# A change to a kernel

A Trainium2 kernel in Tile. Each change is traced through the code before it is run; then its result is given, and at the end why.

## The inputs

From the reference program:

~~~python
D_MODEL = 1024
BATCH = 1
SEQ = 256
DEPTH = 2
GRID_W = 64
CTX_LEN = 256
MIX_HALF = D_MODEL // 2
RET_HEADS = 4
RET_DV = MIX_HALF // RET_HEADS
RET_DK = RET_DV // 2
RET_DECAY_BASE = 5
GLA_HEADS = 4
GLA_DV = MIX_HALF // GLA_HEADS
GLA_DK = GLA_DV // 2
GLA_GATE_RANK = 16
GLA_GATE_TAU = 16.0
SCAN_CHUNK = 64
RET_QK = RET_HEADS * RET_DK
RET_V = RET_HEADS * RET_DV
GLA_QK = GLA_HEADS * GLA_DK
GLA_V = GLA_HEADS * GLA_DV
EVEN_SPLITS = (RET_QK, RET_QK, RET_V, RET_V, GLA_QK, GLA_QK, GLA_V, GLA_V, 2 * GLA_GATE_RANK)
EVEN_PROJ = 2 * RET_QK + 2 * RET_V + 2 * GLA_QK + 2 * GLA_V + 2 * GLA_GATE_RANK
ATT_HEAD_DIM = 64
ATT_Q_HEADS = D_MODEL // ATT_HEAD_DIM
ATT_GROUP = 4
ATT_KV_HEADS = ATT_Q_HEADS // ATT_GROUP
WINDOW = 128
ATT_BLOCK = 128
ATT_QW = ATT_Q_HEADS * ATT_HEAD_DIM
ATT_KVW = ATT_KV_HEADS * ATT_HEAD_DIM
ATT_PROJ = ATT_QW + 2 * ATT_KVW
ROPE_BASE = 10000.0
D_FF = 4 * D_MODEL
DEEPNORM_ALPHA = (2.0 * DEPTH) ** 0.25
LN_EPS = 1e-5
RMS_EPS = 1e-6
def setup_inputs(seed=0):
    out = dict(first_inputs(seed))
    for name, value in second_inputs(seed + 1).items():
        if name != "x":
            out[name + "_2"] = value
    return out
def setup_inputs(seed=0):
    import zlib
    import numpy as np
    out = dict(_drawn_inputs(seed))
    spreads = {}
    factors = {'ev_gla_gk_b': 8.0,
     'ev_gla_norm_g': 8.0,
     'od_sink': 8.0,
     'norm1_g_2': 4.004,
     'norm2_g_2': 7.382,
     'lb_logits_2': 7.178,
     'rec_out_g_2': 8.0,
     'q_norm_g_2': 8.0,
     'k_norm_g_2': 8.0,
     'idx_k_norm_g_2': 6.263,
     'idx_k_norm_b_2': 7.14,
     'attn_out_g_2': 8.0,
     'b_rg_2': 8.0,
     'b_re_2': 28.753}
    for name, (base, spread) in spreads.items():
        noise = np.random.default_rng([zlib.crc32(name.encode()), seed]).standard_normal(out[name].shape)
        drawn = base * np.exp(spread * noise) if base else spread * noise
        out[name] = __import__('jax').numpy.asarray(drawn.astype(out[name].dtype))
    for name, factor in factors.items():
        out[name] = (out[name] * factor).astype(out[name].dtype)
    return out
~~~

## The kernel

This version passes the check below. Parts that the changes do not touch are left out, as marked.

~~~python
import math
from contextlib import ExitStack
import numpy as np
import concourse.bass as bass
import concourse.tile as tile
from concourse import mybir
F32 = mybir.dt.float32
F32R = mybir.dt.float32r
BF = mybir.dt.bfloat16
I32 = mybir.dt.int32
AF = mybir.ActivationFunctionType
OP = mybir.AluOpType
AX = mybir.AxisListType
PS = bass.MemoryType.PSUM
DR = bass.MemoryType.DRAM
# ... lines 16 to 18 left out
def shape_constants():
# ... lines 20 to 58 left out
    for h in (64, 32, 16, 8, 4, 2, 1):
# ... lines 60 to 65 left out
        msk.append((base[:, None] == base[None, :]) & ~second[:, None] & second[None, :])
    msk.append(np.eye(128))
# ... lines 68 to 83 left out
    return {k: np.ascontiguousarray(v, dtype=f) for k, v in c.items()}
CONSTS = shape_constants()
COFF = {}
_o = 0
for _k, _v in CONSTS.items():
# ... lines 89 to 93 left out
def emit(tc, I, out, taps=None, stop=None):
# ... lines 95 to 97 left out
    def nm(p):
        cnt[0] += 1
        return f"{p}{cnt[0]}"
    pe, ve, ac, po, sy = nc.tensor, nc.vector, nc.scalar, nc.gpsimd, nc.sync
    cp = st.enter_context(tc.tile_pool(name="const", bufs=1))
    wr = st.enter_context(tc.tile_pool(name="wraw", bufs=5))
    wh = st.enter_context(tc.tile_pool(name="whi", bufs=4))
    wl = st.enter_context(tc.tile_pool(name="wlo", bufs=4))
    ps_st = st.enter_context(ExitStack())
    psum = {}
    def psum_tags(**tags):
        ps_st.pop_all().close()
        psum["pool"] = ps_st.enter_context(tc.tile_pool(name=nm("psum"), bufs=1, space=PS))
        psum["tags"] = tags
    def pst(tag, shape=(128, 512)):
        return psum["pool"].tile(list(shape), F32, name=nm(tag + "_"), tag=tag, bufs=psum["tags"][tag])
    dp = st.enter_context(tc.tile_pool(name="dram", bufs=1, space=DR))
    ap_ = st.enter_context(tc.tile_pool(name="act", bufs=1))
# ... lines 116 to 122 stand in the diff
        return ap_.tile(list(shape), dt, name=nm("e2_"), tag="e2", bufs=NB["e2"])
    def t1(dt=F32, shape=(128, 256)):
        return ap_.tile(list(shape), dt, name=nm("t1_"), tag="t1", bufs=NB["t1"])
    def t4(dt=F32, shape=(128, 1024)):
        return ap_.tile(list(shape), dt, name=nm("t4_"), tag="b4", bufs=NB["b4"])
    def sm(shape=(128, 16), dt=F32):
        return ap_.tile(list(shape), dt, name=nm("sm_"), tag="sm", bufs=NB["sm"])
# ... lines 130 to 134 left out
    CT = {}
    def cload(names, eng=None):
        for n in names:
            o, w = COFF[n]
            CT[n] = cp.tile([128, w], F32, name="c_" + n)
# ... lines 140 to 149 left out
    cload(["ident", "sel"])
    ident = CT["ident"]
    eps6 = cp.tile([128, 1], F32, name="eps6")
    eps5 = cp.tile([128, 1], F32, name="eps5")
    one = cp.tile([128, 1], F32, name="one")
# ... lines 155 to 157 left out
    mhalf = cp.tile([128, 8], F32, name="mhalf")
# ... lines 159 to 165 left out
    def act(o, i, fn, **k):
        return ac.activation(o, i, fn, **k)
    def split(src, hi, lo, heng=None, leng=None):
        if heng is ve:
            ve.tensor_copy(hi, src)
        else:
            act(hi, src, AF.Copy)
# ... lines 173 to 196 left out
    def h4(dt=F32R):
        return ap_.tile([128, 1024], dt, name=nm("h4_"), tag="b4", bufs=NB["b4"])
    class Opnd:
        def __init__(self, ntok, nk=8):
# ... lines 201 to 203 left out
            self.hi = [h4() for _ in range(g)]
            self.lo = [h4() for _ in range(g)]
# ... lines 206 to 218 left out
        pe.matmul(ps, ah, bh, start=start, stop=False)
        pe.matmul(ps, ah, bl, start=False, stop=False)
        pe.matmul(ps, al, bh, start=False, stop=stop)
    def gemm_f(w2d, c0, ncol, aT, ntok, evac, pairs=False):
        nm_ = ncol // 128
        ps = [mmps((128, ntok)) for _ in range(nm_)]
# ... lines 225 to 234 left out
    def mm_t(ps, aT, tsl, k, w, start, stop, cs=slice(None)):
# ... lines 236 to 239 left out
    def c128(c):
        return slice(c * 128, (c + 1) * 128)
    def gemm_t(w2d, c0, ncol, aT, toks, evac):
        ps = {t: mmps((128, ncol)) for t in toks}
        for half in range(2):
            w = wsplit(wload(kview(w2d, half * 4, 4, c0, ncol)))
            for t in toks:
                for k in range(4):
                    mm_t(ps[t], aT, c128(t), half * 4 + k, w[k], half == 0 and k == 0, half == 1 and k == 3)
                if half == 1:
                    evac(t, ps[t])
    crow = cp.tile([24, 128], F32, name="crow")
    ac.dma_start(crow[0:8], I["c"].rearrange("b (k p) -> (b k) p", p=128))
    ac.dma_start(crow[8:16], I["c_ctx"].rearrange("(k p) -> k p", p=128))
    ac.dma_start(crow[16:24], I["c_2"].rearrange("b (k p) -> (b k) p", p=128))
    csil = cp.tile([24, 128], F32, name="csil")
    act(csil, crow, AF.Silu)
    cps = xps((128, 24))
    pe.transpose(cps, csil, ident[:24, :24])
    cT1 = cp.tile([128, 8, 32], F32, name="cT1")
    cT2 = cp.tile([128, 8, 32], F32, name="cT2")
    po.memset(cT1, 0.0)
# ... lines 262 to 265 left out
    bcol = cp.tile([128, 3, 48], F32, name="bcol")
    for i in range(3):
        br = t1()[:48, :128]
        bsrc = I["b_mod"][i:i + 1] if i < 2 else I["b_ada_2"]
        ac.dma_start(br, bsrc.rearrange("i (j p) -> (i j) p", p=128))
        ps = xps((128, 48))
        pe.transpose(ps, br, ident[:48, :48])
        ve.tensor_copy(bcol[:, i], ps)
    selr = cp.tile([128, 2, 128], F32, name="selr")
    for r in range(2):
        po.tensor_copy(selr[:, r], CT["sel"][:, r:r + 1].to_broadcast([128, 128]))
# ... lines 277 to 283 stand in the diff
        for half in range(2):
            v = wload(kview(w2d, half * 4, 4, blk * 512, 512))
            for k in range(4):
                pe.matmul(ps[32 * k:32 * k + 32, :], cT[:, half * 4 + k, :], v[:, k, :], start=half == 0,
                          stop=half == 1, skip_group_check=True, tile_position=(0, 32 * k))
        ev = t2()
        act(ev, ps, AF.Copy)
        return ev
    def mods_col(i, blk, ev):
        n = MOD[i][3]
        ps = xps((128, 4, 2))
        for j in range(4):
            pe.matmul(ps[:, j], ev[:, j * 128:(j + 1) * 128], CT["sel"][:, 0:2], start=True, stop=True,
                      skip_group_check=True)
        for r in range(n):
            ve.tensor_tensor(cfm[i][:, r, blk * 4:blk * 4 + 4], ps[:, :, r], bcol[:, i, blk * 4:blk * 4 + 4], op=OP.add)
    def mods_row(i, blk, ev, r, dst):
        b1d = MOD[i][1][blk * 512:(blk + 1) * 512]
        bb = t2()
        po.dma_start(bb, bass.AP(tensor=b1d.tensor, offset=b1d.offset, ap=[[0, 128], [1, 512]]))
# ... lines 304 to 315 stand in the diff
    for s, nme in enumerate(("x", "ctx")):
        for a in range(2):
            t_ = t4()
            ac.dma_start(t_, I[nme][0, a * 128:(a + 1) * 128, :])
            xin.append(t_)
    def affine_split(ps, dst, k, nk, c0, n, sc, bi):
# ... lines 322 to 325 left out
        hi, lo = dst.span(k, nk, c0, c0 + n)
        split(hv, hi, lo, heng=ve)
    def transpose_in(srcs, dst, c0, sc, bi, ks=range(0, 8, 2)):
        for k in ks:
            ps = xps((128, 2, 256))
            for j in range(2):
                for a in range(2):
                    pe.transpose(ps[:, j, a * 128:(a + 1) * 128], srcs[a][:, (k + j) * 128:(k + j + 1) * 128], ident)
            affine_split(ps, dst, k, 2, c0, 256, sc, bi)
    W = I["ev_w_in"][0]
    TOK = (0, 1, 2, 3)
    vb = {}
    s1 = cp.tile([128, 2, 8], F32, name="s1_0")
    hT = Opnd(512)
    vps = {t: mmps() for t in TOK}
    for half in range(2):
        mods(0, half)
        mods(0, 2 + half)
        for r in (1, 0):
            ve.tensor_scalar_add(s1[:, r, 4 * half:4 * half + 4], cfm[0][:, r, 8 + 4 * half:12 + 4 * half], 1.0)
            transpose_in(xin[2 * r:2 * r + 2], hT, 256 * r, s1[:, r], vec(0, 0, r), ks=(4 * half, 4 * half + 2))
        w = wsplit(wload(kview(W, half * 4, 4, 2048, 512)))
        for t in TOK:
            for k in range(4):
                mm_t(vps[t], hT, c128(t), half * 4 + k, w[k], half == 0 and k == 0, half == 1 and k == 3)
    for t in TOK:
# ... lines 352 to 354 left out
        act(vb[t], vps[t], AF.Copy)
# ... lines 356 to 359 left out
    th = cp.tile([128, 8], F32, name="th")
    ac.dma_start(th, bass.AP(tensor=I["ev_ret_theta"].tensor, offset=I["ev_ret_theta"].offset, ap=[[0, 128], [1, 8]]))
    lg = cp.tile([128, 8], F32, name="lg")
    ex, u, mk, num = sm((128, 8)), sm((128, 8)), sm((128, 8)), sm((128, 8))
# ... lines 364 to 366 left out
    ve.tensor_scalar(mk, u, 1.0, None, op0=OP.is_equal)
# ... lines 368 to 373 left out
    qa, ka, qb, kb, va = {}, {}, {}, {}, {}
    def ev_f(dst_q, dst_k, sq, sk):
        big = {}
        def f(m, ps):
            if m % 2 == 0:
                big[0] = t4()
            d = big[0][:, (m % 2) * 512:(m % 2) * 512 + 512]
            if m < 2:
                dst_q[m] = d
                act(d, ps, AF.Copy, scale=sq)
            else:
                dst_k[m - 2] = d
                act(d, ps, AF.Copy, scale=sk)
        return f
    def ev_t(dst):
        big = {}
        def f(t, ps):
            if t % 2 == 0:
                big[0] = t4()
            dst[t] = big[0][:, (t % 2) * 512:(t % 2) * 512 + 512]
            act(dst[t], ps, AF.Copy)
        return f
    gate_dram = dp.tile([2, 512, 512], F32, name="gates")
    def ev_gate(i):
        def f(t, ps):
            g = e2()
            act(g, ps, AF.Tanh, scale=0.5)
            ve.scalar_tensor_tensor(g, g, 1.0, ps, op0=OP.add, op1=OP.mult)
# ... lines 402 to 413 stand in the diff
        if grow is not None:
            po.tensor_tensor(g.rearrange("p (a b) -> p a b", a=4), g.rearrange("p (a b) -> p a b", a=4),
# ... lines 416 to 426 stand in the diff
    def av_ps(A_x, A_c, v, head):
        o = xps((128, 4, 128))
        hs = slice(head * 128, (head + 1) * 128)
        for t in range(4):
            terms = []
            if t < 2:
                for sb in range(2):
                    terms.append((A_x[:, sb, t * 128:(t + 1) * 128], v[sb][:, hs]))
            for sb in range(2):
                terms.append((A_c[sb][:, t * 128:(t + 1) * 128], v[2 + sb][:, hs]))
            for j, (a_, b_) in enumerate(terms):
# ... lines 438 to 441 left out
    lraw = t1(F32, (128, 8, 32))
    sy.dma_start(lraw, kview(W, 0, 8, 3072, 32))
    lrh = t1(F32R, (128, 8, 32))
    lrl = t1(F32R, (128, 8, 32))
    split(lraw, lrh, lrl)
    ps = xps()
    for k in range(8):
        mm3(ps[:32, :], lrh[:, k], lrl[:, k], hT[k][0], hT[k][1], k == 0, k == 7)
    act(lrT[:32, :], ps[:32, :], AF.Copy)
# ... lines 451 to 455 left out
    la = []
    for t in range(4):
# ... lines 458 to 462 left out
        ve.tensor_scalar(mn, zp, 0.0, None, op0=OP.min)
        ve.scalar_tensor_tensor(nab, mn, 2.0, zp, op0=OP.mult, op1=OP.subtract)
        act(nab, nab, AF.Exp)
        act(nab, nab, AF.Ln, bias=one)
# ... lines 467 to 478 stand in the diff
        for d in range(2):
            G = CT["gla_f" if d == 0 else "gla_b"]
            qI, kI = t2(), t2()
            qL, kL, qX, kX = t1(), t1(), t1(), t1()
# ... lines 483 to 485 left out
            for c in (2, 3, 0, 1):
                ps = xps()
                pe.matmul(ps[:, :384], la[c][:, d * 256 + blk * 128:d * 256 + blk * 128 + 128], G, start=True, stop=True)
                E = t2()
                act(E[:, :384], ps[:, :384], AF.Exp)
                act(E[:, 384:], ps[:, :128], AF.Exp, scale=-1.0)
                ve.tensor_mul(qI[:, c128(c)], q[:, c128(c)], E[:, 0:128])
                ve.tensor_mul(kI[:, c128(c)], k[:, c128(c)], E[:, 384:])
                Es[c] = E
            for s in range(2):
                cl, ce = 2 * s + later, 2 * s + early
                po.tensor_mul(qL[:, c128(s)], q[:, c128(cl)], Es[cl][:, 128:256])
                po.tensor_mul(kL[:, c128(s)], k[:, c128(ce)], Es[ce][:, 256:384])
            near, far = early, later
            po.tensor_mul(qX[:, c128(near)], q[:, c128(near)], Es[near][:, 128:256])
            ve.tensor_scalar(qX[:, c128(far)], qL[:, c128(0)], Es[near][:, 128 + el:129 + el], None, op0=OP.mult)
            po.tensor_mul(kX[:, c128(later)], k[:, c128(2 + later)], Es[2 + later][:, 256:384])
            ve.tensor_scalar(kX[:, c128(early)], kL[:, c128(1)], Es[2 + later][:, 128 + el:129 + el], None, op0=OP.mult)
            V.append((qI, kI, qL, kL, qX, kX))
        for hd in range(2):
            head = 2 * blk + hd
# ... lines 507 to 513 left out
            for sb in range(2):
                m(pc[sb][:, 0:256], fkX[pr, c128(sb)], fqX[pr, :], True, False)
                m(pc[sb][:, 0:256], bkX[pr, c128(sb)], bqX[pr, :], False, True)
            for sb in range(2):
                for s in range(2):
                    tgt = pc[sb][:, 256:512] if s else px[:, sb, :]
                    c = 2 * s + sb
                    m(tgt[:, c128(sb)], fkI[pr, c128(c)], fqI[pr, c128(c)])
                    if sb == 0:
                        m(tgt[:, c128(1)], fkL[pr, c128(s)], fqL[pr, c128(s)])
                    else:
                        m(tgt[:, c128(0)], bkL[pr, c128(s)], bqL[pr, c128(s)])
                    m(pb[:, c, :], bkI[pr, c128(c)], bqI[pr, c128(c)])
            Ac = [t2(), t2()]
            Ax = t2((F32), (128, 2, 256))
            for sb in range(2):
                act(Ac[sb], pc[sb], AF.Copy)
            act(Ax, px, AF.Copy)
            for sb in range(2):
# ... lines 533 to 542 stand in the diff
        for hd in range(2):
            head = 2 * blk + hd
            pr = slice(64 * hd, 64 * hd + 64)
            lf, lb = lg[:, head:head + 1], lg[:, 4 + head:5 + head]
# ... lines 547 to 560 left out
            for sb in range(2):
                pc = xps()
                pe.matmul(pc, ka[blk][pr, 256 + 128 * sb:384 + 128 * sb], qa[blk][pr, :], start=True, stop=True)
                ve.tensor_mul(Ac[sb][:, :256], pc[:, :256], DX[:, sb, :])
                ve.tensor_mul(Ac[sb][:, 256:], pc[:, 256:], DI[:, sb, :])
            px = xps((128, 2, 256))
            for sb in range(2):
# ... lines 568 to 574 stand in the diff
    prow = cp.tile([64, 128], F32, name="prow")
    ac.dma_start(prow[0:32], I["ln_g"].rearrange("i j (k p) -> (i j k) p", p=128))
    ac.dma_start(prow[32:64], I["ln_b"].rearrange("i j (k p) -> (i j k) p", p=128))
    ps = xps((128, 64))
    pe.transpose(ps, prow, ident[:64, :64])
    pcol = cp.tile([128, 2, 2, 2, 8], F32, name="pcol")
    ve.tensor_copy(pcol.rearrange("p g i j k -> p (g i j k)"), ps)
    def sc_bias(i, j, cs, cb, name, nrow=2):
        s_ = cp.tile([128, nrow, 8], F32, name=name + "s")
        b_ = cp.tile([128, nrow, 8], F32, name=name + "b")
        for r in range(nrow):
            ve.tensor_scalar_add(b_[:, r], cs[r], 1.0)
            ve.tensor_mul(s_[:, r], b_[:, r], pcol[:, 0, i, j])
# ... lines 588 to 601 stand in the diff
        (eng or po).dma_start(t_, bass.AP(tensor=src_ap.tensor, offset=src_ap.offset, ap=[[0, 128], [1, 1024]]))
        return t_
    def ln_stats(z, bs, hf):
        ve.bn_stats(bs[:, hf], z[:, hf * 512:(hf + 1) * 512])
    def ln_apply(z, bs):
        mv = sm((128, 4))
# ... lines 608 to 612 left out
    def keep_x(z, rows, dst):
        xn = t4()
        po.tensor_tensor(xn, z, rows[0], op=OP.mult)
        po.tensor_tensor(xn, xn, rows[1], op=OP.add)
        po.dma_start(dst, xn)
# ... lines 618 to 620 left out
        ve.tensor_mul(tmp, ps, gate[:, cs])
        ve.scalar_tensor_tensor(z[:, cs], z[:, cs], ALPHA, tmp, op0=OP.mult, op1=OP.add)
    HF = (slice(0, 512), slice(512, 1024))
# ... lines 624 to 629 stand in the diff
        z[t] = t4()
        po.dma_start(z[t], I["x" if t < 2 else "ctx"][0, (t % 2) * 128:(t % 2) * 128 + 128, :])
        bst[t] = sm((128, 2, 6))
    h2T = Opnd(512)
    ps = {t: mmps() for t in (2, 3, 0, 1)}
    for half in (1, 0):
        w = wsplit(wload(kview(Wo, half * 4, 4, 0, 512)))
        for t in (2, 3, 0, 1):
            for k in range(4):
                mm_t(ps[t], yT, c128(t), half * 4 + k, w[k], half == 1 and k == 0, half == 0 and k == 3)
    for t in (2, 3, 0, 1):
        resid_half(ps[t], z[t], g1[t // 2], HF[0], e2())
        ln_stats(z[t], bst[t], 0)
    w = {}
    for half in (1, 0):
        for k, x_ in enumerate(wsplit(wload(kview(Wo, half * 4, 4, 512, 512)))):
            w[half * 4 + k] = x_
    for r in (1, 0):
        for t in (2 * r, 2 * r + 1):
            ps = mmps()
            for j, k in enumerate((4, 5, 6, 7, 0, 1, 2, 3)):
                mm_t(ps, yT, c128(t), k, w[k], j == 0, j == 7)
            resid_half(ps, z[t], g1[r], HF[1], e2())
# ... lines 653 to 657 left out
    for k in range(8):
        tap(f"h2h{k}", h2T[k][0].bitcast(F32))
        tap(f"h2l{k}", h2T[k][1].bitcast(F32))
# ... lines 661 to 680 stand in the diff
    def hidden(ps, hid, j, n):
        r, s = e2()[:, :n], e2()[:, :n]
        act(r, ps, AF.Relu)
# ... lines 684 to 695 left out
    def w2_mm(w, hid, t):
        ps = mmps()
        for k in range(4):
            mm_t(ps, hid, c128(t), k, w[k], k == 0, k == 3)
# ... lines 700 to 702 left out
    ps = [mmps() for _ in range(4)]
# ... lines 704 to 708 left out
    for c in range(1, 9):
        if c < 8:
            hids.append(Opnd(512, nk=4))
        pw = []
        for u in range(2):
# ... lines 714 to 721 left out
            if c == 8:
                pw.append(w)
                continue
            for t in range(4):
# ... lines 726 to 728 left out
                if c == 1:
                    act(acc[t][:, HF[u]], ps, AF.Copy)
                else:
                    ve.tensor_add(acc[t][:, HF[u]], ps, acc[t][:, HF[u]])
# ... lines 733 to 738 stand in the diff
                    xr = t2()
                    po.dma_start(xr, tok_rows(xcres if r else xres, t % 2)[:, cs])
                    po.tensor_tensor(acc[t][:, cs], acc[t][:, cs], g2[r][:, cs], op=OP.mult)
                    ve.scalar_tensor_tensor(acc[t][:, cs], xr, ALPHA, acc[t][:, cs], op0=OP.mult, op1=OP.add)
    while fills:
        fill()
    s1_1, b1_1 = sc_bias(0, 1, [vec(1, 1, r) for r in range(2)], [vec(1, 0, r) for r in range(2)], "ln01")
    xres1 = dp.tile([256, 1024], F32, name="xres1")
    hT = Opnd(512)
    for r in (1, 0):
        for t in (2 * r, 2 * r + 1):
            bs = sm((128, 2, 6))
            for hf in range(2):
                ps = w2_mm(pw[hf], hids[7], t)
                tmp = e2()
                ve.tensor_mul(tmp, ps, g2[r][:, HF[hf]])
# ... lines 755 to 757 left out
        transpose_in([acc[2 * r], acc[2 * r + 1]], hT, 256 * r, s1_1[:, r], b1_1[:, r])
    for a in range(2):
        keep_x(acc[a], lnr, tok_rows(xres1, a))
    for k in range(8):
        tap(f"hh{k}", hT[k][0].bitcast(F32))
        tap(f"hl{k}", hT[k][1].bitcast(F32))
# ... lines 764 to 766 left out
    identb = cp.tile([128, 128], BF, name="identb")
    ve.tensor_copy(identb, ident)
    cload_into(t4(), ["cosk", "sink", "perm", "wm"])
    wmb = cp.tile([128, 2, 128], BF, name="wmb")
    ve.tensor_copy(wmb.rearrange("p a b -> p (a b)"), CT["wm"])
    sinkr = cp.tile([128, 16], F32, name="sinkr")
    po.dma_start(sinkr, bass.AP(tensor=I["od_sink"].tensor, offset=I["od_sink"].offset, ap=[[0, 128], [1, 16]]))
    nsink = cp.tile([128, 16], F32, name="nsink")
# ... lines 775 to 777 left out
    W = I["od_w_qkv"][0]
    def rope(raw, dst):
        ps = xps((128, 256))
        pe.matmul(ps, CT["perm"], raw, start=True, stop=True)
        tmp = t1()
        ve.tensor_mul(tmp, ps, CT["sink"])
        po.tensor_mul(dst, raw, CT["cosk"])
        ve.tensor_add(dst, dst, tmp)
# ... lines 786 to 813 left out
        def ev_q(m, ps, cb=cb):
# ... lines 815 to 896 left out
    W = I["od_w_out"][0]
    def od_out(cb, half):
        r = wr.tile([128, 2048], F32, name=nm("wr_"), tag="wr")
        v = r.rearrange("p (k f) -> p k f", k=4)
        for a in range(2):
            sy.dma_start(v[64 * a:64 * a + 64], bass.AP(
                tensor=W.tensor, offset=W.offset + (half * 512 + a * 256) * 1024 + cb * 512,
                ap=[[1024, 64], [64 * 1024, 4], [1, 512]]))
        return v
    g1 = brow1024(mods_dram[1][0, 2048:3072])
    lnr = [brow1024(I["ln_g"][1, 0]), brow1024(I["ln_b"][1, 0])]
    s2, b2 = sc_bias(1, 0, [vec(1, 4, 0)], [vec(1, 3, 0)], "ln10", nrow=1)
    z, bst = {}, {}
    for t in range(2):
        z[t] = t4()
        po.dma_start(z[t], tok_rows(xres1, t))
        bst[t] = sm((128, 2, 6))
    h2T = Opnd(256)
    xres2 = dp.tile([256, 1024], F32, name="xres2")
    for cb in range(2):
        w = sum([wsplit(od_out(cb, half)) for half in range(2)], [])
        for t in range(2):
            ps = mmps()
            for k in range(8):
                mm_t(ps, aT, c128(t), k, w[k], k == 0, k == 7)
            resid_half(ps, z[t], g1, HF[cb], e2())
            ln_stats(z[t], bst[t], cb)
            if cb == 1:
                tap(f"z1_{t}", z[t])
# ... lines 926 to 932 left out
    for c in range(9):
        pw = []
        for u in range(2):
# ... lines 936 to 943 left out
            if c:
                pw.append(wsplit(wload(kview(W2, (c - 1) * 4, 4, u * 512, 512))))
                if c == 8:
                    continue
                for t in range(2):
                    for k in range(4):
                        mm_t(accp[t, u], hids[c - 1], c128(t), k, pw[u][k], c == 1 and k == 0, False)
    for t in range(2):
        for hf in range(2):
            for k in range(4):
                mm_t(accp[t, hf], hids[7], c128(t), k, pw[hf][k], False, k == 3)
    n_row = cp.tile([16, 128], F32, name="n_row")
    ac.dma_start(n_row[0:8], I["norm1_g_2"].rearrange("i (k p) -> (i k) p", p=128))
    ac.dma_start(n_row[8:16], I["norm2_g_2"].rearrange("i (k p) -> (i k) p", p=128))
    ps = xps((128, 16))
    pe.transpose(ps, n_row, ident[:16, :16])
    ncol = cp.tile([128, 16], F32, name="ncol")
    ve.tensor_copy(ncol, ps)
    sB1 = cp.tile([128, 8], F32, name="sB1")
    sB2 = cp.tile([128, 8], F32, name="sB2")
# ... lines 964 to 966 left out
    g2 = brow1024(mods_dram[1][0, 5120:6144])
    lnr = [brow1024(I["ln_g"][1, 1]), brow1024(I["ln_b"][1, 1])]
    x2 = []
    xs = []
    def rms_rows(x, sq_to):
        ss = sm((128, 1))
        act(sq_to, x, AF.Square, accum_out=ss)
        rsqrt(ss, ss, 1e-6, 1.0 / 1024)
        return ss
    for a in range(2):
# ... lines 977 to 979 left out
        bs = sm((128, 2, 6))
        for hf in range(2):
            resid_half(accp[a, hf], zz, g2, HF[hf], e2())
# ... lines 983 to 986 left out
        x2.append(zz)
        w_ = t4()
        ss = rms_rows(zz, w_)
        ve.tensor_scalar(w_, zz, ss, None, op0=OP.mult)
        xs.append(w_)
    tap("x2", x2[0])
# ... lines 993 to 997 left out
    W = I["w_in_2"][0]
# ... lines 999 to 1008 left out
    sy.dma_start(kraw_, kview(W, 0, 8, 4096, 72))
# ... lines 1010 to 1012 left out
    ps = xps((72, 256))
    for k in range(8):
        mm3(ps, ikh[:, k], ikl[:, k], hB[k][0], hB[k][1], k == 0, k == 7)
    ikw = t1(F32, (72, 256))
    act(ikw, ps, AF.Copy)
    colp = cp.tile([128, 8], F32, name="colp")
    for nme, cc in (("q_norm_g_2", 0), ("k_norm_g_2", 1), ("idx_k_norm_g_2", 2), ("idx_k_norm_b_2", 3)):
        for a in range(2):
            ac.dma_start(colp[64 * a:64 * a + 64, cc:cc + 1], I[nme].rearrange("i p -> p i"))
    ve.tensor_scalar(colp[:, 0:1], colp[:, 0:1], 0.125, None, op0=OP.mult)
    orow = cp.tile([8, 128], F32, name="orow")
    ac.dma_start(orow[0:4], I["rec_out_g_2"].rearrange("i (k p) -> (i k) p", p=128))
    ac.dma_start(orow[4:8], I["attn_out_g_2"].rearrange("i (k p) -> (i k) p", p=128))
    ps = xps((128, 8))
    pe.transpose(ps, orow, ident[:8, :8])
    ocol = cp.tile([128, 8], F32, name="ocol")
    ve.tensor_copy(ocol, ps)
    ikT = t1()
    iws = []
    for t in range(2):
        ps = xps((128, 72))
        pe.transpose(ps, ikw[:, t * 128:(t + 1) * 128], ident[:72, :72])
        iw = sm((128, 8))
        act(iw, ps[:, 64:72], AF.Copy, scale=8.0 ** -0.5)
        iws.append(iw)
        bs, mv = sm((128, 6)), sm((128, 2))
# ... lines 1039 to 1041 left out
        n_ = t1()[:, :128]
# ... lines 1043 to 1045 left out
        pe.transpose(ps2, n_, ident)
        act(ikT[:, t * 128:(t + 1) * 128], ps2, AF.Identity, scale=colp[:, 2:3], bias=colp[:, 3:4])
    iqT = t4()
    gemm_f(W, 3584, 512, hB, 256,
           lambda m, ps: act(iqT[:, m * 256:(m + 1) * 256], ps, AF.Copy, scale=0.125))
    M = []
    for tq in range(2):
        nk = 128 * (tq + 1)
        sc = t1()[:, :nk]
        work = t1()[:, :nk]
        per = 512 // nk
        groups = [[2 * (j + i) + o for j in range(per)] for i in range(0, 4, per) for o in range(2)]
        for gi, grp in enumerate(groups):
            ps = xps((128, per, nk))
            for j, hh in enumerate(grp):
# ... lines 1061 to 1065 left out
            for j, hh in enumerate(grp):
                first = admt[:, 0:128] if tq == 0 else admt[:, 128:384]
                ve.scalar_tensor_tensor(sc, r[:, j], iws[tq][:, hh:hh + 1], first if gi == 0 and j == 0 else sc,
                                        op0=OP.mult, op1=OP.add)
        tap(f"score{tq}", sc)
        src = sc
        for rnd in range(8):
            m8 = sm((128, 8))
# ... lines 1074 to 1084 left out
    ve.tensor_tensor(mxl, lbr[0], lbr[1], op=OP.max)
# ... lines 1086 to 1106 left out
        ps = xps((128, 4, 128))
# ... lines 1108 to 1119 left out
    def ev_qk(dst, cc):
        def f(t, ps):
            sq = t2()
            act(sq, ps, AF.Square)
            ss = sm((128, 8))
            ve.tensor_reduce(ss, sq.rearrange("p (h d) -> p h d", h=8), axis=AX.X, op=OP.add)
            rsqrt(ss, ss, 1e-6, 1.0 / 64)
            n_ = t2()
            ve.tensor_tensor(n_.rearrange("p (h d) -> p h d", h=8), ps.rearrange("p (h d) -> p h d", h=8),
                             ss[:, :, None].to_broadcast([128, 8, 64]), op=OP.mult)
            p2 = xps((128, 4, 128))
            for m in range(4):
                pe.transpose(p2[:, m], n_[:, m * 128:(m + 1) * 128], ident)
            act(dst.rearrange("p (m n) -> p m n", m=4)[:, :, t * 128:(t + 1) * 128], p2, AF.Copy,
                scale=colp[:, cc:cc + 1])
# ... lines 1135 to 1146 left out
        ps = xps((128, 4, 128))
# ... lines 1148 to 1155 left out
    for h in range(4):
        Es = []
        for t in range(2):
            E = t4()
            ev = E.rearrange("p (l n) -> p l n", l=8)
# ... lines 1161 to 1203 left out
    for t in range(2):
        sq = t2()
        act(sq, o2[t].rearrange("p a b -> p (a b)"), AF.Square)
        ss = sm((128, 4))
# ... lines 1208 to 1219 left out
    ps = xps((8, 384))
# ... lines 1221 to 1230 left out
    for tq in range(2):
# ... lines 1232 to 1234 left out
        for hh in range(8):
            pr = slice(64 * (hh % 2), 64 * (hh % 2) + 64)
            blk = hh // 2
# ... lines 1238 to 1257 left out
        at = t2()
# ... lines 1259 to 1262 left out
        sq = t2()
        act(sq, at, AF.Square)
        ss = sm((128, 8))
        ve.tensor_reduce(ss, sq.rearrange("p (h d) -> p h d", h=8), axis=AX.X, op=OP.add)
        rsqrt(ss, ss, 1e-6, 1.0 / 64)
        ve.tensor_tensor(at.rearrange("p (h d) -> p h d", h=8), at.rearrange("p (h d) -> p h d", h=8),
                         ss[:, :, None].to_broadcast([128, 8, 64]), op=OP.mult)
        out_T(at, 4, tq)
    W = I["w_out_2"][0]
    g1 = brow1024(mods_dram[2][0, 2048:3072])
    x3, h2r = [None] * 2, []
    for cb in range(2):
        ps = {t: mmps() for t in range(2)}
        cs = slice(cb * 512, (cb + 1) * 512)
        for half in range(2):
            w = wsplit(wload(kview(W, half * 4, 4, cb * 512, 512)))
            for t in range(2):
                for k in range(4):
                    mm_t(ps[t], mixT, c128(t), half * 4 + k, w[k], half == 0 and k == 0, half == 1 and k == 3)
        for t in range(2):
            tmp = t2()
            ve.tensor_mul(tmp, ps[t], g1[:, cs])
            ve.tensor_add(x2[t][:, cs], x2[t][:, cs], tmp)
    x3 = x2
    tap("x3", x3[0])
# ... lines 1288 to 1291 left out
    for t in range(2):
        w_ = t4()
        ss = rms_rows(x3[t], w_)
        ve.tensor_scalar(w_, x3[t], ss, None, op0=OP.mult)
        xs.append(w_)
    hm = [t4() for _ in range(2)]
    for k in range(0, 8, 2):
        ps = xps((128, 2, 256))
        for j in range(2):
            for a in range(2):
                pe.transpose(ps[:, j, a * 128:(a + 1) * 128], xs[a][:, (k + j) * 128:(k + j + 1) * 128], ident)
# ... lines 1303 to 1307 left out
    rws = [brow1024(mods_dram[2][0, 4096:5120]), brow1024(mods_dram[2][0, 3072:4096]), brow1024(I["norm2_g_2"][0])]
    po.tensor_scalar(rws[0], rws[0], 1.0, None, op0=OP.add)
    po.tensor_mul(rws[0], rws[0], rws[2])
    xhl = []
    xs_dram = dp.tile([256, 1024], F32, name="xs_dram")
    for t in range(2):
        po.tensor_mul(xs[t], xs[t], rws[0])
        ve.tensor_add(xs[t], xs[t], rws[1])
        po.dma_start(xs_dram[t * 128:(t + 1) * 128, :], xs[t])
        hi, lo = h4(), h4()
        split(xs[t], hi, lo)
        xhl.append((hi, lo))
    wg = cp.tile([128, 8, 20], F32, name="wg")
    ac.dma_start(wg[:, :, 0:4], I["w_rg_2"][0].rearrange("(k p) f -> p k f", p=128))
    ac.dma_start(wg[:, :, 4:20], I["w_re_2"][0].rearrange("(k p) f -> p k f", p=128))
    brt = cp.tile([128, 20], F32, name="brt")
    ac.dma_start(brt[:, 0:4], bass.AP(tensor=I["b_rg_2"].tensor, offset=I["b_rg_2"].offset, ap=[[0, 128], [1, 4]]))
    ac.dma_start(brt[:, 4:20], bass.AP(tensor=I["b_re_2"].tensor, offset=I["b_re_2"].offset, ap=[[0, 128], [1, 16]]))
    ps = xps((20, 256))
    for k in range(8):
        pe.matmul(ps, wg[:, k], hmk[k], start=k == 0, stop=k == 7)
    lgT = t1(F32, (20, 256))
    act(lgT, ps, AF.Copy)
    ps = xps((128, 2, 20))
    for t in range(2):
        pe.transpose(ps[:, t], lgT[:, t * 128:(t + 1) * 128], ident[:20, :20])
    R_ = cp.tile([128, 400], F32, name="route")
    rt = {}
    off = 0
    def rv(name, *shape):
        nonlocal off
        n = int(np.prod(shape))
        v = R_[:, off:off + n]
# ... lines 1341 to 1354 left out
        ve.tensor_reduce(mx, src, axis=AX.X, op=OP.max)
        ve.tensor_tensor(oh, src, mx.to_broadcast([128, 2, 4]), op=OP.is_equal)
        ve.tensor_tensor(oh, oh, tie, op=OP.mult)
        ve.tensor_reduce(tm2, oh, axis=AX.X, op=OP.max)
        ve.tensor_tensor(oh, oh, tm2.to_broadcast([128, 2, 4]), op=OP.is_equal)
# ... lines 1360 to 1362 left out
    ve.tensor_tensor(eg, gl, gm.to_broadcast([128, 2, 4]), op=OP.subtract)
    act(eg, eg, AF.Exp)
    ve.tensor_reduce(gate, eg, axis=AX.X, op=OP.add)
# ... lines 1366 to 1368 left out
    ve.tensor_reduce(ein, em, axis=AX.X, op=OP.add)
    oh1, oh2, m1, m2, e2 = rv("oh1", 2, 4), rv("oh2", 2, 4), rv("m1", 2, 1), rv("m2", 2, 1), rv("e2", 2, 4)
    first_max(ein, oh1, m1)
    ve.scalar_tensor_tensor(e2, oh1, -3.0e38, ein, op0=OP.mult, op1=OP.add)
    first_max(e2, oh2, m2)
    ew, w1_, w2_, comb = rv("ew", 2, 1), rv("w1", 2, 1), rv("w2", 2, 1), rv("comb", 2, 4)
    ve.tensor_tensor(ew, m2, m1, op=OP.subtract)
    act(ew, ew, AF.Exp)
    ve.scalar_tensor_tensor(w1_, ew, 1.0, gate, op0=OP.add, op1=OP.mult)
    ve.reciprocal(w1_, w1_)
    ve.tensor_tensor(w2_, w1_, ew, op=OP.mult)
    ve.tensor_tensor(comb, oh1, w1_.to_broadcast([128, 2, 4]), op=OP.mult)
    ve.tensor_tensor(oh2, oh2, w2_.to_broadcast([128, 2, 4]), op=OP.mult)
    ve.tensor_tensor(comb, comb, oh2, op=OP.add)
    ones = cp.tile([128, 128], F32, name="ones")
    po.memset(ones, 1.0)
    ps = xps((128, 3, 4))
    pe.matmul(ps[:, 0], CT["lt"], g_oh[:, 0], start=True, stop=True, skip_group_check=True)
    pe.matmul(ps[:, 1], CT["lt"], g_oh[:, 1], start=True, stop=False, skip_group_check=True)
    pe.matmul(ps[:, 1], ones, g_oh[:, 0], start=False, stop=True, skip_group_check=True)
    pe.matmul(ps[:, 2], ones, g_oh[:, 0], start=True, stop=False, skip_group_check=True)
    pe.matmul(ps[:, 2], ones, g_oh[:, 1], start=False, stop=True, skip_group_check=True)
    rk4, rank = rv("rk4", 2, 4), rv("rank", 2, 1)
    ve.tensor_tensor(rk4, ps[:, 0:2], g_oh, op=OP.mult)
    ve.tensor_reduce(rank, rk4, axis=AX.X, op=OP.add)
# ... lines 1394 to 1398 left out
    ovi = cp.tile([128, 2], I32, name="ovi")
# ... lines 1400 to 1403 left out
    for t in range(2):
        for g in range(4):
            ve.tensor_scalar(Gv[:, t, g], CT["slot"], rank[:, t], g_oh[:, t, g:g + 1], op0=OP.is_equal, op1=OP.mult)
        act(Gr[:, t * 512:(t + 1) * 512], Gf[:, t * 512:(t + 1) * 512], AF.Copy)
    GT = h4()
    for t in range(2):
        ps = xps((128, 4, 128))
        for g in range(4):
            pe.transpose(ps[:, g], Gv[:, t, g], ident)
        act(GT[:, t * 512:(t + 1) * 512], ps.rearrange("p a b -> p (a b)"), AF.Copy)
    cbs = cp.tile([128, 4, 4], F32, name="cbs")
    ps = xps((128, 4, 4))
# ... lines 1416 to 1420 left out
    for k in range(8):
        for part in range(2):
# ... lines 1423 to 1425 left out
            if part == 0:
                act(xg[k][0], ps, AF.Copy)
            else:
                ve.tensor_copy(xg[k][1], ps)
    acc = [t4() for _ in range(2)]
    def experts(steps):
# ... lines 1432 to 1448 left out
        def down(step, hh, hl_):
            wsrc, _, _, _, gts, e, first = step
# ... lines 1451 to 1480 left out
        for step in steps:
            wsrc, xop, sl, cb, _, e, _ = step
# ... lines 1483 to 1498 left out
    with tc.If(ovn > 0):
# ... lines 1500 to 1502 left out
        o_, _ = COFF["slot"]
# ... lines 1504 to 1510 left out
        ps = xps((128, 256))
# ... lines 1512 to 1515 left out
        ps = xps((128, 4))
# ... lines 1517 to 1539 left out
    g2 = brow1024(mods_dram[2][0, 5120:6144])
# ... lines 1541 to 1547 left out
def kernel(**inputs):
# ... lines 1549 to 1551 left out
    arrays, I = {}, {}
    data = dict(inputs)
    data["consts"] = const_array()
    for name, a in data.items():
        a = np.ascontiguousarray(a)
        arrays[name + "_in"] = a
        I[name] = nc.dram_tensor(name + "_in", a.shape, mybir.dt.from_np(a.dtype), kind="ExternalInput").ap()
# ... lines 1559 to 1563 left out
~~~

## The check

Each version is built for the chip and then run in the instruction-level simulator with its race detector on. The run must end, and the outputs must be finite and agree with the reference within bounds. A version can fail by a data race, a semaphore race, a deadlock, NaN or inf, wrong values, a read of memory that it has not written, or a refusal by the build. The simulator fills memory that was never written with NaN and refuses most reads of bytes that still belong to an earlier tile. Tile gives a tile its slot at its first write; tiles of one tag take their slots in the order in which the code first writes them, while other ready work may be reordered; a deadlock over slots is found when the kernel is built.

## Change 1, to the kernel above

~~~diff
--- before.py
+++ after.py
@@ -116,7 +116,7 @@
     def tap(name, ap):
         if taps and name in taps:
             sy.dma_start(taps[name], ap)
-    NB = {"t2": 9, "e2": 3, "b4": 22, "t1": 8, "sm": 24}
+    NB = {"t2": 8, "ro": 4, "e2": 3, "b4": 21, "t1": 6, "sm": 24}
     def t2(dt=F32, shape=(128, 512)):
         return ap_.tile(list(shape), dt, name=nm("t2_"), tag="t2", bufs=NB["t2"])
     def e2(dt=F32, shape=(128, 512)):
@@ -277,7 +277,7 @@
     MOD = [(I["w_mod"][0], I["b_mod"][0], cT1, 2), (I["w_mod"][1], I["b_mod"][1], cT1, 2),
            (I["w_ada_2"][0], I["b_ada_2"][0], cT2, 1)]
     cfm = [cp.tile([128, n, 48], F32, name=f"cfm{i}") for i, (_, _, _, n) in enumerate(MOD)]
-    mods_dram = [dp.tile([1, 6144], F32, name=f"mods{i}") for i in range(3)]
+    mods_dram = [dp.tile([n, 6144], F32, name=f"mods{i}") for i, n in enumerate((2, 1, 1))]
     def mods_ev(i, blk):
         w2d, _, cT, _ = MOD[i]
         ps = xps()
@@ -304,12 +304,16 @@
         ps = xps()
         pe.matmul(ps, selr[:, r], ev, start=True, stop=True)
         ve.tensor_add(dst, ps, bb)
-    def mods(i, blk, rows=None, col=True):
+    def mods(i, blk):
+        mods_col(i, blk, mods_ev(i, blk))
+    def mods_rows(i, blk, col=False):
         ev = mods_ev(i, blk)
         if col:
             mods_col(i, blk, ev)
-        for r, dst in (rows or {}).items():
-            mods_row(i, blk, ev, r, dst[:, (blk % 2) * 512:(blk % 2) * 512 + 512])
+        for r in range(2 if i == 0 else 1):
+            o = t2()
+            mods_row(i, blk, ev, r, o)
+            po.dma_start(mods_dram[i][r:r + 1, blk * 512:(blk + 1) * 512], o[0:1, :])
     def vec(i, v, r):
         return cfm[i][:, r, v * 8:v * 8 + 8]
     xin = []
@@ -402,12 +406,16 @@
             po.dma_start(gate_dram[i, t * 128:(t + 1) * 128, :], g)
         return f
     yT = Opnd(512)
-    def rms_gate(head, o_ps, gi, gcol, grow, kchunk):
+    def rms_head(o_ps):
+        o = ap_.tile([128, 512], F32, name=nm("ro_"), tag="ro", bufs=NB["ro"])
+        act(o, o_ps.rearrange("p a b -> p (a b)"), AF.Copy)
         sq = t2()
-        act(sq, o_ps.rearrange("p a b -> p (a b)"), AF.Square)
+        po.tensor_tensor(sq, o, o, op=OP.mult)
         ss = sm((128, 4))
         ve.tensor_reduce(ss, sq.rearrange("p (a b) -> p a b", a=4), axis=AX.X, op=OP.add)
         rsqrt(ss, ss, 4e-6, 4.0 / 128)
+        return o, ss
+    def gate_head(o, ss, gi, gcol, grow, kchunk):
         g = t2()
         sy.dma_start(g.rearrange("p (a b) -> p a b", a=4),
                      gate_dram[gi, :, gcol:gcol + 128].rearrange("(a p) f -> p a f", p=128))
@@ -416,11 +424,10 @@
                              grow[:, None, :].to_broadcast([128, 4, 128]), op=OP.mult)
         y = t2()
         for a in range(4):
-            ve.scalar_tensor_tensor(y[:, a * 128:(a + 1) * 128], o_ps[:, a, :], ss[:, a:a + 1],
-                                    g[:, a * 128:(a + 1) * 128], op0=OP.mult, op1=OP.mult)
+            ve.scalar_tensor_tensor(y[:, c128(a)], o[:, c128(a)], ss[:, a:a + 1], g[:, c128(a)], op0=OP.mult, op1=OP.mult)
         ps = xps()
         for a in range(4):
-            pe.transpose(ps[:, a * 128:(a + 1) * 128], y[:, a * 128:(a + 1) * 128], ident)
+            pe.transpose(ps[:, c128(a)], y[:, c128(a)], ident)
         hi, lo = yT[kchunk]
         act(hi, ps, AF.Copy)
         ve.tensor_sub(lo, ps, hi.bitcast(F32))
@@ -467,12 +474,12 @@
         po.tensor_sub(mn, mn, nab)
         la.append(mn)
     gemm_f(W, 1536, 512, hT, 512, ev_f(qb, kb, 0.125, 1.0))
-    gemm_t(W, 2560, 512, hT, TOK, ev_gate(1))
-    tap("qb", qb[0])
-    tap("la", la[0])
+    mods_rows(0, 4)
+    mods_rows(0, 5)
     ngr = cp.tile([128, 128], F32, name="ngr")
     ac.dma_start(ngr, bass.AP(tensor=I["ev_gla_norm_g"].tensor, offset=I["ev_gla_norm_g"].offset,
                               ap=[[0, 128], [1, 128]]))
+    heads = []
     for blk in range(2):
         q, k = qb[blk], kb[blk]
         V = []
@@ -533,10 +540,19 @@
                 ve.copy_predicated(Ax[:, sb, c128(sb)], CT["below"].bitcast(I32), pb[:, sb, :])
                 ve.copy_predicated(Ac[sb][:, 256 + 128 * sb:384 + 128 * sb], CT["below"].bitcast(I32), pb[:, 2 + sb, :])
             o = av_ps(Ax, Ac, vb, head)
-            rms_gate(head, o, 1, head * 128, ngr, 4 + head)
+            heads.append(rms_head(o))
+    gemm_t(W, 2560, 512, hT, TOK, ev_gate(1))
+    for h_, (o, ss) in enumerate(heads):
+        gate_head(o, ss, 1, h_ * 128, ngr, 4 + h_)
+    for blk in (6, 8):
+        mods(0, blk)
     gemm_f(W, 0, 512, hT, 512, ev_f(qa, ka, 1.0, 0.125))
+    for blk in (7, 9):
+        mods(0, blk)
     gemm_t(W, 512, 512, hT, TOK, ev_t(va))
-    gemm_t(W, 1024, 512, hT, TOK, ev_gate(0))
+    mods_rows(0, 10)
+    mods_rows(0, 11)
+    heads = []
     cload_into(t4(), ["rdp", "rdm"])
     cload_into(t4(), ["rxf", "rxb"])
     for blk in range(2):
@@ -568,7 +584,10 @@
                 pe.matmul(px[:, sb, :], ka[blk][pr, 128 * sb:128 * sb + 128], qa[blk][pr, :256], start=True, stop=True)
             ve.tensor_mul(Ax, px, DI)
             o = av_ps(Ax, Ac, va, head)
-            rms_gate(head, o, 0, head * 128, None, head)
+            heads.append(rms_head(o))
+    gemm_t(W, 1024, 512, hT, TOK, ev_gate(0))
+    for h_, (o, ss) in enumerate(heads):
+        gate_head(o, ss, 0, h_ * 128, None, h_)
     for k in range(8):
         tap(f"yT{k}", yT[k][0].bitcast(F32))
         tap(f"yL{k}", yT[k][1].bitcast(F32))
@@ -588,14 +607,6 @@
             ve.tensor_mul(b_[:, r], b_[:, r], pcol[:, 1, i, j])
             ve.tensor_add(b_[:, r], b_[:, r], cb[r])
         return s_, b_
-    g1 = [t4() for _ in range(2)]
-    g2 = [t4() for _ in range(2)]
-    for blk in (4, 5):
-        mods(0, blk, rows={0: g1[0], 1: g1[1]}, col=False)
-    for blk in (6, 7, 8, 9):
-        mods(0, blk)
-    for blk in (10, 11):
-        mods(0, blk, rows={0: g2[0], 1: g2[1]}, col=False)
     s2, b2 = sc_bias(0, 0, [vec(0, 4, r) for r in range(2)], [vec(0, 3, r) for r in range(2)], "ln00")
     def brow1024(src_ap, eng=None):
         t_ = t4()
@@ -624,6 +635,7 @@
     xcres = dp.tile([256, 1024], F32, name="xcres")
     xres = dp.tile([256, 1024], F32, name="xres")
     Wo = I["ev_w_out"][0]
+    g1 = [brow1024(mods_dram[0][r, 2048:3072]) for r in range(2)]
     lnr = [brow1024(I["ln_g"][0, 0]), brow1024(I["ln_b"][0, 0])]
     z, bst = {}, {}
     for t in (2, 3, 0, 1):
@@ -661,20 +673,12 @@
     if stop == "l0a":
         st.close()
         return
-    def row_out(i, blk, col=False):
-        def f():
-            ev = mods_ev(i, blk)
-            if col:
-                mods_col(i, blk, ev)
-            o = t2()
-            mods_row(i, blk, ev, 0, o)
-            po.dma_start(mods_dram[i][0:1, blk * 512:(blk + 1) * 512], o[0:1, :])
-        return f
     fills = [lambda b=b: mods(1, b) for b in (0, 2, 1, 3, 6, 8, 7, 9)]
-    fills += [row_out(1, b) for b in (4, 5, 10, 11)]
+    fills += [lambda b=b: mods_rows(1, b) for b in (4, 5, 10, 11)]
     fills += [lambda b=b: mods(2, b) for b in (0, 2, 1, 3)]
-    fills += [row_out(2, b) for b in (4, 5)] + [row_out(2, b, True) for b in (6, 8, 7, 9)]
-    fills += [row_out(2, b) for b in (10, 11)]
+    fills += [lambda b=b: mods_rows(2, b) for b in (4, 5)]
+    fills += [lambda b=b: mods_rows(2, b, True) for b in (6, 8, 7, 9)]
+    fills += [lambda b=b: mods_rows(2, b) for b in (10, 11)]
     def fill():
         if fills:
             fills.pop(0)()
@@ -733,6 +737,7 @@
             fill()
         if c == 7:
             lnr = [brow1024(I["ln_g"][0, 1]), brow1024(I["ln_b"][0, 1])]
+            g2 = [brow1024(mods_dram[0][r, 5120:6144]) for r in range(2)]
             for t in (2, 3, 0, 1):
                 r = t // 2
                 for cs in HF:
~~~

### Trace

1. The hunks, in order.
- `NB`: t2 9 to 8, new tag `ro` with 4, e2 stays 3, b4 22 to 21, t1 8 to 6, sm stays 24.
- `mods_dram`: the first tile grows to 2 rows of 6144.
- `mods` loses its row form. `mods_rows` makes a t2 tile per row, calls `mods_row`, and stores one row to DRAM from the GpSimd queue.
- `rms_gate` becomes `rms_head` (copy to an `ro` tile, square on GpSimd, reduce, rsqrt) and `gate_head` (gate load, multiply, transpose, write `yT`).
- The first branch runs `mods_rows(0, 4)` and `(0, 5)`, collects `heads`, then runs the gate GEMM, then four `gate_head` calls. `mods` 6, 8, 7 and 9 and rows 10, 11 move forward.
- The second branch gets the same reordering.
- The block that built `g1` and `g2` goes. `brow1024` reads of `mods_dram[0]` replace it, `g1` before the out projection and `g2` at c == 7.
- `fills` uses `mods_rows`.

2. Space per partition. t2, at 2048 bytes a slot, loses 2048. b4, at 4096, loses 4096. t1, at 1024, loses 2048. `ro` adds 4 × 2048 = 8192. The sum is 8192 − 8192 = 0. The DRAM tile takes no SBUF. Space does not grow, so the total holds as it was.

3. Do 8 t2 slots suffice in the first branch? For d = 0 the first writes are E, qI, kI, E, E, E, which is 6. For d = 1 the kept tiles are qI and kI of d = 0, then qI, kI and four E: 2 + 2 + 4 = 8. The E tiles of d = 0 have all their readers earlier in the code, so they come free. In `hd`, the four qI/kI tiles stay, then Ac, Ac, Ax and `sq` make 8. The t2 count fits exactly.

4. Do 6 t1 slots suffice there? The line is `qL, kL, qX, kX = t1(), t1(), t1(), t1()`, run once for each d. `t1` uses tag "t1" with `bufs=NB["t1"]`, now 6. The tiles are kept by `V.append((qI, kI, qL, kL, qX, kX))`, and the `hd` loop starts only after both directions are appended.
 - blk = 0, d = 0: qL and kL are written by `po.tensor_mul(qL[:, c128(s)], ...)` and its kL partner, and qX and kX follow. That is 4 slots.
 - blk = 0, d = 1: qL and kL take slots 5 and 6. `po.tensor_mul(qX[:, c128(near)], ...)` is the first write of a seventh tile and kX would be the eighth.

5. Can one of the first six be free by then? Their readers in the printed `hd` loop are `m(pc[sb][:, 0:256], fkX[pr, c128(sb)], fqX[pr, :], True, False)`, `m(tgt[:, c128(1)], fkL[pr, c128(s)], fqL[pr, c128(s)])` and `m(tgt[:, c128(0)], bkL[pr, c128(s)], bqL[pr, c128(s)])`. `pr` covers one partition half for each `hd`, so each tile is read at hd = 0 and again at hd = 1. A release needs every accessor, so all six are held until hd = 1's matmuls.

6. Could ready work be pulled forward, with hd = 1's matmuls on fkL and fqL running before bqX exists? They write hd = 1's `px` and `pc`, PSUM tiles made after hd = 0's `o = xps((128, 4, 128))` in `av_ps`. The first write of that `o` reads Ax, and Ax is first written after both Ac tiles in t2 order. Ac comes from `act(Ac[sb], pc[sb], AF.Copy)`, which needs `m(pc[sb][:, 0:256], bkX[...], bqX[...], False, True)`. In that same tag order, `o` has its first write before the later `xps` tiles, and `o` needs bqX. The creation lines of `pc` and `px` are left out. If they use another tag, hd = 1's `pc` still needs its own bank beside hd = 0's unreleased ones, and t2 order holds as well: hd = 0's Ac must be written before any later t2 tile. Even with hd = 1's fkL reads hoisted, bqX and bkX need two free slots, and hd = 1's other first-direction reads stand behind the same PSUM chain.

7. The cycle is therefore: bqX's first write waits for a t1 release, the release waits for hd = 1's reads, and those wait behind hd = 0's output, which reads bqX. The old count of 8 equals the eight kept tiles exactly, which agrees with the passing code. Lines 483–485 and 507–513 are left out; the printed names fqL, fkL, fqX, fkX, bqL, bkL, bqX and bkX account for all eight.

8. The remaining places. `ro`: the first branch makes four `rms_head` results, and `gate_head` reads them before the second branch's first `ro` write, so 4 fit. The four kept `ss` tiles are few against 24 sm slots.

9. Is `rms_head` legal on GpSimd? `po.tensor_tensor(sq, o, o, op=OP.mult)` has SBUF operands only, since ScalarE copies PSUM into `o` first. The Trainium skill's PSUM page bars GpSimd from PSUM, and no operand here is there.

10. b4 in the second branch: hT stays live to the late `gemm_t(W, 1024, ...)` with 8 tiles. yT chunks 4 to 7 hold 4, qa/ka 2, va 2 and the two constant loads 2, which is 18 against 21. The yT chunks 0 to 3 are first written after hT's last read. The tag of `la` is left out, so that part stays open.

11. DRAM rows: `g1` reads columns 2048:3072, written by blocks 4 and 5 for both rows. `g2` reads 5120:6144, written by blocks 10 and 11. `range(2 if i == 0 else 1)` matches the row counts 2, 1, 1. `vec(0, 3, r)` and `vec(0, 4, r)` need blocks 6 to 9, which run in the second branch's setup. Each writer precedes its reader, and Tile tracks the DRAM tile.

12. Weighing. The reordered data flow is covered by its writers, and the t2 and `ro` counts fit. The t1 count does not: eight tiles must be live together and six slots exist, whatever the schedule. It stops at the seventh tile of blk = 0, before any value is computed. The forecast is a deadlock over slots of tag "t1", found when the kernel is built.

Verdict before the run: it deadlocks (chance of passing: 3 in 100).

### Result

The version deadlocked.

~~~text
DeadlockException: Deadlock detected!
Tile t1_156_776 (needed by I-810, InstTensorTensor from kernel.py::507) is waiting for a slot of tag 't1' of pool 'act' (bufs=6); all of that tag's slots are held by t1_140_732, t1_141_733, t1_142_734, t1_143_735, t1_154_774, t1_155_775.
Tile wr_296_1475 (needed by I-1476, InstDMACopy from kernel.py::178) is waiting for a slot of tag 'wr' of pool 'wraw' (bufs=5); all of that tag's slots are held by wr_269_1299, wr_270_1305, wr_274_1321, wr_275_1327, wr_295_1469.
If the tiles on a line above must be live at the same time, raise bufs= for their tag or give some of them another tag.
  line 1565, in kernel: with tile.TileContext(nc) as tc:
~~~

## Trying a fix

Steps 4, 5 and 7 found it: `t1_156_776`, needed by I-810, is the seventh tile; the six slots are held by `t1_140` to `t1_143` of d = 0 and `t1_154`, `t1_155` of d = 1. The wait of `wr_296_1475` is likely a consequence.

~~~diff
--- before.py
+++ after.py
@@ -117,5 +117,5 @@
         if taps and name in taps:
             sy.dma_start(taps[name], ap)
-    NB = {"t2": 8, "ro": 4, "e2": 3, "b4": 21, "t1": 6, "sm": 24}
+    NB = {"t2": 9, "e2": 3, "b4": 22, "t1": 8, "sm": 24}
     def t2(dt=F32, shape=(128, 512)):
         return ap_.tile(list(shape), dt, name=nm("t2_"), tag="t2", bufs=NB["t2"])
@@ -407,6 +407,10 @@
         return f
     yT = Opnd(512)
+    ro = {}
     def rms_head(o_ps):
-        o = ap_.tile([128, 512], F32, name=nm("ro_"), tag="ro", bufs=NB["ro"])
+        n = len(heads) % 2
+        if n == 0:
+            ro[0] = t4()
+        o = ro[0][:, n * 512:n * 512 + 512]
         act(o, o_ps.rearrange("p a b -> p (a b)"), AF.Copy)
         sq = t2()
~~~

Eight t1 slots hold the eight tiles. Dropping `ro` frees 8192 bytes, which pay for t1, b4 and t2 at their old counts, so space equals the passing kernel's. Four heads now take two b4 tiles; in the first branch the earlier kernel held up to four yT tiles there. In the second, step 10's 18 becomes 20 of 22, so left-out b4 tiles are the main risk, with a fault hidden by this one next. Chance of passing: 74 in 100.

The patched version passed the check.

The run bears out that eight t1 slots end the wait, and that two b4 tiles can carry four heads beside `hT`. The patch cures the fault for the check; the patched version was not run on a chip. It gives up the `ro` tag and the lower t1, t2 and b4 counts, and keeps the new order of the work. No run tested the return of t2 to 9 or of b4 to 22 alone, so neither is shown to be needed.

## Why change 1 failed

The rule, from the message and the code, is that tiles that must be live together must not outnumber their tag's `bufs`. `V.append((qI, kI, qL, kL, qX, kX))` keeps both directions' tiles for both `hd` trips. The passing kernel's `"t1": 8` matched those tiles exactly, with no slot to spare. The part of the cycle through hd = 1's PSUM tiles is inferred, since the message names only the holders.

On a chip. The build stops while the instructions are being ordered, so no program exists and nothing reaches a chip.

The trace in hindsight. Steps 4, 5 and 7 decided it: eight live tiles against six slots, with the stop at the seventh, bqX. Recounted, the space sum in step 2 is 8192 bytes lost and 8192 gained, and on the printed lines step 3's t2 peak is 8.

The second waiting tag, `wr`, was not foreseen. The patched version passes with its `bufs=5` unchanged, which agrees with a consequence of the t1 wait.

Steps 6 and 7 rested partly on the left-out creation of `px` and `pc`; the result confirms the stall but not the PSUM part of the chain. Step 10 left the tag of `la` open. The patched version passes with the heads in b4, t2 at 9 and b4 at 22, so it does not test whether the change's t2 at 8 and b4 at 21 would suffice. It showed no second fault.

To carry over. When a change lowers a tag's `bufs` or keeps more of its tiles live, count the tiles of that tag that must be live at once, those kept across loop trips for later reads included, and compare that peak with `bufs`.
